# A change to a kernel

A Trainium2 kernel in raw Bass. Each change is traced through the code before it is run; then its result is given, and at the end why.

## The inputs

From the reference program:

~~~python
D_MODEL = 2048
BATCH = 1
SEQ = 256
DEPTH = 1
CTX_LEN = 256
GRID_W = 64
POOL_W = 1024
POOL_WINDOWS = (2, 4, 8, 16)
POOL_GROUP = POOL_W // len(POOL_WINDOWS)
GDN_HEADS = 8
GDN_DK = 128
GDN_DV = 128
GDN_W = GDN_HEADS * GDN_DV
CONV_W = 4
CONV_LEFT = 2
CHUNK = 64
D_FF = 5632
N_MOD = 9
EPS = 1e-6
COL_QKV = POOL_W
COL_Z = COL_QKV + 3 * GDN_W
COL_BA = COL_Z + GDN_W
IN_COLS = COL_BA + 4 * GDN_HEADS
kernel_name = "hybrid_pool_gdn_macaron_dit_block"
_drawn_inputs = setup_inputs
def setup_inputs(seed: int = 0) -> dict:
    key = jax.random.key(seed)
    ks = jax.random.split(key, 20)
    f32 = jnp.float32
    D = D_MODEL
    nrm = lambda k, s, sc: jax.random.normal(k, s, f32) * sc
    dt = jnp.exp(jax.random.uniform(ks[9], (DEPTH, 2, GDN_HEADS), f32, np.log(1e-3), np.log(1e-1)))
    return {
        "x": nrm(ks[0], (BATCH, SEQ, D), 1.0),
        "c": nrm(ks[1], (BATCH, D), 1.0),
        "ctx": nrm(ks[2], (BATCH, CTX_LEN, D), 1.0),
        "c_ctx": nrm(ks[3], (D,), 1.0),
        "w_ada": nrm(ks[4], (DEPTH, D, N_MOD * D), 0.3 * D ** -0.5),
        "b_ada": nrm(ks[5], (DEPTH, N_MOD * D), 0.01),
        "norm_g": 1.0 + nrm(ks[6], (DEPTH, 3, D), 0.05),
        "w_in": nrm(ks[7], (DEPTH, D, IN_COLS), D ** -0.5),
        "conv_w": nrm(ks[8], (DEPTH, CONV_W, 3 * GDN_W), CONV_W ** -0.5),
        "a_log": jnp.log(jax.random.uniform(ks[10], (DEPTH, 2, GDN_HEADS), f32, 1.0, 16.0)),
        "dt_bias": dt + jnp.log(-jnp.expm1(-dt)),
        "o_norm_g": 1.0 + nrm(ks[11], (DEPTH, GDN_DV), 0.05),
        "w_pool": nrm(ks[12], (DEPTH, len(POOL_WINDOWS), POOL_GROUP, POOL_GROUP), POOL_GROUP ** -0.5),
        "pool_scale": 1.0 + nrm(ks[13], (DEPTH, POOL_W), 0.1),
        "w_out": nrm(ks[14], (DEPTH, D, D), D ** -0.5),
        "ffn_w_in": nrm(ks[15], (DEPTH, 2, D, 2 * D_FF), D ** -0.5),
        "ffn_w_out": nrm(ks[16], (DEPTH, 2, D_FF, D), D_FF ** -0.5),
        "final_g": 1.0 + nrm(ks[17], (D,), 0.05),
    }
def setup_inputs(seed=0):
    import zlib
    import numpy as np
    out = dict(_drawn_inputs(seed))
    spreads = {}
    factors = {'ctx': 5.425,
     'c_ctx': 8.0,
     'b_ada': 8.0,
     'norm_g': 6.74,
     'a_log': 4.65,
     'dt_bias': 2.745,
     'o_norm_g': 8.0,
     'pool_scale': 6.762}
    for name, (base, spread) in spreads.items():
        noise = np.random.default_rng([zlib.crc32(name.encode()), seed]).standard_normal(out[name].shape)
        drawn = base * np.exp(spread * noise) if base else spread * noise
        out[name] = __import__('jax').numpy.asarray(drawn.astype(out[name].dtype))
    for name, factor in factors.items():
        out[name] = (out[name] * factor).astype(out[name].dtype)
    return out
~~~

## The kernel

This version passes the check below. Parts that the changes do not touch are left out, as marked.

~~~python
from contextlib import ExitStack
import numpy as np
import concourse.bass as bass
from concourse import mybir
F32 = mybir.dt.float32
F32R = mybir.dt.float32r
ALU = mybir.AluOpType
ACT = mybir.ActivationFunctionType
ds = bass.ds
P = 128
D = 2048
KT = D // P
SEQ = 256
# ... lines 14 to 28 left out
TILE_K = 2
# ... lines 30 to 34 left out
K_TILES = KT // TILE_K
# ... lines 36 to 44 left out
GROUP_FF = 4
GROUPS = D_FF // (GROUP_FF * P)
PAIRS = GROUP_FF // 2
N_OUT = D // TILE_N
OUT_TILES = GROUP_FF // TILE_K
UP_TILES = PAIRS * K_TILES
GROUP_TILES = UP_TILES + N_OUT * OUT_TILES
# ... lines 52 to 58 left out
T_HEADS = T_FFN1 + GROUPS * GROUP_TILES
# ... lines 60 to 62 left out
T_END = T_FFN2 + GROUPS * GROUP_TILES
def transfers(t):
    if t < 2 * GROUP_TILES:
        return TILE_K if t < 2 * UP_TILES else 1
    if T_HEADS <= t < T_POOL:
        return TILE_K
    base = T_FFN1 if t < T_HEADS else T_FFN2
    inside = base <= t and (t - base) % GROUP_TILES < UP_TILES
# ... lines 71 to 112 left out
def host_constants():
# ... lines 114 to 116 left out
    def waves(steps):
        e = np.arange(steps).astype(np.float32)[:, None] * omega
        both = np.concatenate([np.sin(e), np.cos(e)], axis=-1).astype(np.float32)
        return both.T.reshape(8, P, steps).transpose(1, 0, 2).reshape(P, -1)
    i, j = np.arange(P)[:, None], np.arange(P)[None, :]
    ident = (i == j)
    masks = [FAR * (i < j), FAR * (i > j), i <= j, i >= j, np.ones((P, P))]
    masks = np.stack([m.astype(np.float32) for m in masks], axis=1).reshape(P, -1)
    pools = []
    for w in POOL_WINDOWS:
        lo, hi = np.clip(t - w // 2, 0, SEQ - 1), np.clip(t + w // 2 - 1, 0, SEQ - 1)
        inside = (t[None, :] >= lo[:, None]) & (t[None, :] <= hi[:, None])
        m = inside / (hi - lo + 1)[:, None] - np.eye(SEQ)
        pools.append(m.T.astype(np.float32))
    pools = np.stack(pools, axis=1)
    sel = np.concatenate([i % 32 == s for s in range(2)], axis=1)
    tail = np.concatenate([sel, np.ones((P, 1)), waves(SEQ // GRID_W), waves(GRID_W), ident], axis=1)
    return {"tail": tail.astype(np.float32), "masks": masks,
            "pools": np.ascontiguousarray(pools.reshape(SEQ, -1))}
def laid_out(given):
    def features(a):
        return np.ascontiguousarray(a.reshape(SEQ, KT, P).transpose(2, 1, 0))
    def columns(a):
        return a.reshape(-1, P).T
    host = host_constants()
    cols = [columns(given[n]) for n in
            ("c", "c_ctx", "b_ada", "norm_g", "conv_w", "pool_scale", "o_norm_g", "final_g")]
    w = given["w_ada"][0, :, :3 * D].reshape(KT, P, 3, KT, P)
    first = w[:, :, 0:2].transpose(3, 0, 1, 2, 4).reshape(ADA_SS, KT, P, ADA_W)
    gate = w[:, :, 2].reshape(KT, P, ADA_GATE, ADA_W).transpose(2, 0, 1, 3)
    ada = np.concatenate([first, gate]).reshape(ADA_SS + ADA_GATE, ADA_Q, KT // ADA_Q, P, ADA_W)
    out = {"xT": features(given["x"]), "ctxT": features(given["ctx"]),
           "cols": np.ascontiguousarray(np.concatenate(cols + [host["tail"]], axis=1)),
           "ada": np.ascontiguousarray(ada.transpose(0, 1, 3, 2, 4).reshape(
               ADA_SS + ADA_GATE, ADA_Q, P, -1)),
           "masks": host["masks"], "pools": host["pools"],
           "w_out": np.ascontiguousarray(given["w_out"][0].reshape(2, KT // 2, P, KT, P).transpose(
               3, 0, 2, 1, 4).reshape(KT, 2, P, TILE))}
    assert out["cols"].shape == (P, N_COLS)
    for n in ("w_ada", "w_in", "a_log", "dt_bias", "w_pool", "ffn_w_in", "ffn_w_out"):
        out[n] = given[n]
    return out
MASKED, CUM, ONES, N_MASK = 0, 2, 4, 5
def build(nc, xT, ctxT, cols_in, ada_in_w, masks_in, pools_in, w_out_t, w_ada, w_in, a_log, dt_bias,
          w_pool, ffn_w_in, ffn_w_out, out):
    def scratch(name, shape):
        return nc.dram_tensor(name, shape, F32, kind="Internal").ap()
    d_khT, d_kd, d_vb = (scratch("d_khT", (HEADS, P, 4 * P)), scratch("d_kd", (HEADS, P, 6 * P)),
                         scratch("d_vb", (HEADS, P, 8 * P)))
    d_q, d_z, d_aq = (scratch("d_q", (HEADS, P, SEQ)), scratch("d_z", (HEADS, P, SEQ)),
                      scratch("d_aq", (HEADS, P, 4 * P)))
    d_uf = scratch("d_uf", (HEADS, P, 8, P))
    d_gc = scratch("d_gc", (2 * HEADS, NTOK))
    d_x = scratch("d_x", (HEADS, NBLK, 8, BLK, BLK))
    d_xp = scratch("d_xp", (HEADS, NBLK, 8, BLK, BLK))
    es = ExitStack()
    with es:
        def sb(name, shape, dt=F32, stack=es):
            return stack.enter_context(nc.sbuf_tensor(name, shape, dt))
        sems = {}
        def sem(name):
# ... lines 178 to 209 stand in the diff
        cols_c = cols[:, C_CONV:C_CONV + 105]
        with ExitStack() as st:
            h_ctx = sb("h_ctx", [P, KT, SEQ], stack=st)
            sg = sb("sg", [P, 2, NTOK], stack=st)
            hf = sb("hf", [P, 2, NTOK], stack=st)
            ub, sq = sg, hf
            rb = sg[:, 0, 0:SEQ]
            nacc = sb("nacc", [P, NTOK], stack=st)
            cpad = sb("cpad", [P, KT, 32], stack=st)
            arow = sb("arow", [P, 2, ADA_W], stack=st)
# ... lines 220 to 225 stand in the diff
                hth1 = sb("hth1", [P, GROUP_FF, NTOK], F32R, stack=second)
                htl1 = sb("htl1", [P, GROUP_FF, NTOK], F32R, stack=second)
            with ExitStack() as third:
                wba = sb("wba", [P, KT, N_BA], stack=third)
                wbah = sb("wbah", [P, KT, N_BA], F32R, stack=third)
# ... lines 231 to 236 stand in the diff
            u = sb("u", [P, 4, 2, SEQ], stack=mix)
            with ExitStack() as prep_only:
                rowc = sb("rowc", [P, 2, 2 * HEADS], stack=prep_only)
                baT = sb("baT", [N_BA, NTOK], stack=prep_only)
                sp_t = sb("sp_t", [P, 6, 4, 2 * HEADS], stack=prep_only)
                gct = sb("gct", [2 * HEADS, NTOK], stack=prep_only)
            LT = sb("LT", [P, BLK, BLK], stack=mix)
            XL = sb("XL", [P, BLK, BLK], stack=mix)
            XP = sb("XP", [P, BLK, BLK], stack=mix)
            tm = sb("tm", [P, BLK * BLK // 4], stack=mix)
            CX = sb("CX", [P, 8, BLK], stack=mix)
            CP = sb("CP", [P, 8, BLK], stack=mix)
            UF = sb("UF", [P, 8, P], stack=mix)
            with ExitStack() as one:
                mk = sb("mk", [P, N_MASK, P], stack=one)
                pq = sb("pq", [P, SEQ + 4], stack=one)
                pk = sb("pk", [P, 2, SEQ + 4], stack=one)
                pv = sb("pv", [P, 2, SEQ + 4], stack=one)
                kT = sb("kT", [P, 2, SEQ], stack=one)
                vT = sb("vT", [P, 2, SEQ], stack=one)
                qT = sb("qT", [P, SEQ], stack=one)
                zs = sb("zs", [P, SEQ], stack=one)
                E = sb("E", [P, 8, P], stack=one)
                gcb = sb("gcb", [P, 2, NTOK], stack=one)
                AY = sb("AY", [P, 8, P], stack=one)
                AT = sb("AT", [P, 4, P], stack=one)
                Aq = sb("Aq", [P, 4, P], stack=one)
                AqT = sb("AqT", [P, 4, P], stack=one)
                kh = sb("kh", [P, 4, P], stack=one)
                khT = sb("khT", [P, 4, P], stack=one)
                kd = sb("kd", [P, 6, P], stack=one)
                vb = sb("vb", [P, 8, P], stack=one)
                sqq = sb("sqq", [P, SEQ], stack=one)
                ssk = sb("ssk", [P, 4], stack=one)
                ssb = sb("ssb", [P, 4], stack=one)
                rs = sb("rs", [P, 4], stack=one)
            with ExitStack() as two:
                FI = sb("FI", [P, 2, 8, P], stack=two)
                GI = sb("GI", [P, 8, 2 * BLK], stack=two)
                Y32 = sb("Y32", [P, 8, BLK], stack=two)
                Y64 = sb("Y64", [P, 8, 2 * BLK], stack=two)
                s_khT = sb("s_khT", [P, 2, 4, P], stack=two)
                s_kd = sb("s_kd", [P, 2, 6, P], stack=two)
                s_vb = sb("s_vb", [P, 2, 8, P], stack=two)
                s_q = sb("s_q", [P, 2, SEQ], stack=two)
                s_z = sb("s_z", [P, 2, SEQ], stack=two)
                s_aq = sb("s_aq", [P, 2, 4, P], stack=two)
                S = sb("S", [P, 2, P], stack=two)
                o = sb("o", [P, 2, P], stack=two)
                vbp = sb("vbp", [P, 2, P], stack=two)
                vn = sb("vn", [P, 2, P], stack=two)
                yt = sb("yt", [P, SEQ], stack=two)
                osq = sb("osq", [P, 2, P], stack=two)
                oss = sb("oss", [P, 2], stack=two)
                oms = sb("oms", [P, 2], stack=two)
# ... lines 292 to 296 left out
        ada_used, arow_set, mini_done, cols_set = (
            sem("ada_used"), sem("arow_set"), sem("mini_done"), sem("cols_set"))
# ... lines 299 to 304 left out
        v_done, xh_done, x_ready = sem("v_done"), sem("xh_done"), sem("x_ready")
# ... lines 306 to 349 left out
        def tiles(r, per, t):
            return r * per + (t + 1)
# ... lines 352 to 365 left out
        def _(sp):
# ... lines 367 to 371 left out
            def load(r, per, t, src):
                sp.wait_ge(lo_done, tiles(r, per, t))
# ... lines 374 to 382 left out
            def up_source(f, r, s, p, k):
                off = s * (GROUP_FF * P) + p * 2 * P
                cols_ = slice(off, off + 2 * P) if isinstance(r, int) else ds(r * (GROUP_FF * P) + off, 2 * P)
                return w_gu_v[f][:, TILE_K * k:TILE_K * (k + 1), :, cols_]
            def down_source(f, r, s, n, k):
                off = s * GROUP_FF + k * TILE_K
                rows = slice(off, off + TILE_K) if isinstance(r, int) else ds(r * GROUP_FF + off, TILE_K)
                return w_dn_v[f][:, rows, n * TILE_N:(n + 1) * TILE_N]
            def group_loads(f, r, s, base):
                for j in range(UP_TILES):
                    load(r, GROUP_TILES, base + j, up_source(f, r, s, *divmod(j, K_TILES)))
                for j in range(N_OUT * OUT_TILES):
                    load(r, GROUP_TILES, base + UP_TILES + j, down_source(f, r, s, *divmod(j, OUT_TILES)))
            def first_load(t):
                if t < 2 * UP_TILES:
                    g, j = divmod(t, UP_TILES)
                    load(0, 0, t, up_source(0, 0, g, *divmod(j, K_TILES)))
                else:
                    g, j = divmod(t - 2 * UP_TILES, N_OUT * OUT_TILES)
                    load(0, 0, t, down_source(0, 0, g, *divmod(j, OUT_TILES)))
# ... lines 403 to 418 left out
            for t in range(13, 2 * GROUP_TILES):
# ... lines 420 to 423 left out
            with sp.Fori(0, GROUPS - 2) as r:
                group_loads(0, r, 2, 2 * GROUP_TILES)
# ... lines 426 to 499 left out
            def out_load(t):
                d, k = t % KT, t // KT
                sp.wait_ge(lo_done, tiles(0, 0, T_WOUT + t))
# ... lines 503 to 559 left out
        def _(pe):
# ... lines 561 to 604 left out
            def up_tile(f, r, t, p, k):
                pe.wait_ge(lo_done, tiles(r, GROUP_TILES, t) + RAW)
# ... lines 607 to 609 left out
            def down_block(f, r, t, n, ht_h, ht_l, ready=None):
                def part(q, kk):
                    k, a = divmod(kk, TILE_K)
                    w = slice(a * TILE_N + q * P, a * TILE_N + (q + 1) * P)
                    return product(ps[:, 4 * (n % 2) + q, 0:NT[f]], wh[:, (t + k) % HL, w],
                                   wl[:, (t + k) % HL, w], ht_h[:, kk, 0:NT[f]], ht_l[:, kk, 0:NT[f]],
                                   kk == 0, kk == GROUP_FF - 1)
                def mark(i, q, kk):
                    if q == 3 and kk % TILE_K == TILE_K - 1:
                        i.then_inc(tile_used, 1)
                    elif kk == GROUP_FF - 1:
                        i.then_inc(down_done[f], 1)
                if n == 0:
                    for k in range(OUT_TILES):
                        if ready is not None:
                            pe.wait_ge(F[f]["h_ready"], ready(k))
                        pe.wait_ge(lo_done, tiles(r, GROUP_TILES, t + k) + RAW)
                        for kk in range(TILE_K * k, TILE_K * (k + 1)):
                            for q in range(4):
                                mark(part(q, kk), q, kk)
                else:
                    pe.wait_ge(lo_done, tiles(r, GROUP_TILES, t + OUT_TILES - 1) + RAW)
                    for q in range(4):
                        for kk in range(GROUP_FF):
                            mark(part(q, kk), q, kk)
            def first_groups():
# ... lines 636 to 651 left out
                for kk in range(KT - 2 * TILE_K, KT):
                    t = kk // TILE_K
                    pe.wait_ge(lo_done, tiles(0, 0, t) + RAW)
                    pe.wait_ge(x_ready, kk + 1)
                    i = up_block(0, t, 0, kk)
                    if kk % TILE_K == TILE_K - 1:
                        i.then_inc(tile_used, 1)
                    if kk == KT - 2 * TILE_K:
                        ada_columns(ADA_SS - 1, 6)
                for pair in range(1, 2 * PAIRS):
                    free = 0 if pair % 2 else 4
                    if pair == 1:
                        pe.wait_ge(cols_set, ADA_SS)
                    else:
                        pe.wait_ge(F[0]["hf_done"], 2 * (pair - 1))
                        pe.wait_ge(cols_set, ADA_SS + 3 * (pair - 1))
                    for k in range(K_TILES):
                        up_tile(0, 0, pair * K_TILES + k, pair % 2, k)
                        hook = (pair - 1) * K_TILES + k
                        for m in GATE_QUARTERS[hook]:
                            j, q = divmod(m, ADA_Q)
                            if q == 0:
                                pe.wait_ge(F[0]["hf_done"], 2 * pair)
                                pe.wait_ge(arow_set, ADA_SS + j - 1)
                            ada_quarter(q, free + j % 2, gate_t[:, m % GATE_RING],
                                        gate_in[m % GATE_RING], 16 * (m // GATE_RING + 1))
                        for j in GATE_SUMS[hook]:
                            ada_columns(ADA_SS + j, free + 2)
                pe.wait_ge(cols_set, ADA_SS + ADA_GATE)
                for g, (ht_h, ht_l) in enumerate(((hth, htl), (hth1, htl1))):
                    for n in range(N_OUT):
                        if g == 0 and n < 2:
                            pe.wait_ge(F[0]["hf_done"], 2 * GROUP_FF - 2 + 2 * n)
                        elif n < 2:
                            pe.wait_ge(gated[0], gates(0, 0, g - 1, n + 3))
                        else:
                            pe.wait_ge(gated[0], gates(0, 0, g, n - 1))
                        down_block(0, 0, 2 * UP_TILES + (g * N_OUT + n) * OUT_TILES, n, ht_h, ht_l,
                                   lambda k: (g + 1) * GROUP_FF)
            def group(f, r, s, base, x_base=None, reduced=False):
                for p in range(PAIRS):
                    pe.wait_ge(gated[f], gates(f, r, s - 1, 3 + p))
                    if p == 1 and reduced:
                        pe.wait_ge(red_out, r + (s - PIECE_FROM))
                    for k in range(K_TILES):
                        if x_base is not None and p == 0:
                            pe.wait_ge(x_ready, x_base + 2 * k + 2)
                        up_tile(f, r, base + p * K_TILES + k, p, k)
                        if reduced and p == 0 and 1 <= k <= 4:
                            if k == 1:
                                pe.wait_ge(acc_done, steps(r, s - 1, KT))
                                pe.wait_ge(gated[f], gates(f, r, s - 1, 4))
                            i = reduce(k - 1)
                            if k == 4:
                                i.then_inc(red_pe, 1)
                for n in range(N_OUT):
                    if n < 2:
# ... lines 709 to 715 stand in the diff
                if half == 0:
                    pe.wait_ge(lo_done, tiles(0, 0, t) + RAW)
                for a in range(4 * half, 4 * half + 4):
                    w = slice(a * P, (a + 1) * P)
                    i = product(ps[:, d % 2, 0:SEQ], wh[:, t % HL, w], wl[:, t % HL, w],
                                yh[:, a, :], yl[:, a, :], a == 0, a == 7)
                if half:
                    i.then_inc(tile_used, 1)
            def out_heads(d, heads):
                t = T_WOUT + KT + d
                if heads[0] == 0:
                    pe.wait_ge(lo_done, tiles(0, 0, t) + RAW)
                    pe.wait_ge(gated[2], PER_DOWN[2] + (KT - 1 if d == 0 else KT if d < 4 else KT + d - 3))
                for a in heads:
                    pe.wait_ge(HS["y_lo"], at("y_lo", a, 1))
                    w = slice(a * P, (a + 1) * P)
                    i = product(ps[:, d % 4, 0:SEQ], wh[:, t % HL, w], wl[:, t % HL, w],
                                yh[:, 8 + a, :], yl[:, 8 + a, :], a == 0, a == 7)
                if heads[-1] == HEADS - 1:
                    i.then_inc(tile_used, 1)
            def token_tile(n, k):
                t = T_POOL + n * K_TILES + k
                if k == 0:
                    if n == 0:
                        pe.wait_ge(HS["evac_dve"], at("evac_dve", HEADS - 1, 1))
                        pe.wait_ge(HS["evac_act"], at("evac_act", HEADS - 1, 1))
                    else:
                        pe.wait_ge(HS["evac_act"], at("evac_act", HEADS - 1, 3))
                pe.wait_ge(lo_done, tiles(0, 0, t) + RAW)
                for a in range(TILE_K):
                    kk = TILE_K * k + a
                    w = slice(a * TILE_N, (a + 1) * TILE_N)
                    for q in range(SEQ // P):
                        x_ = slice(q * P, (q + 1) * P)
                        i = product(ps[:, 2 * n + q, :], xh[:, kk, x_], xl[:, kk, x_],
                                    wh[:, t % HL, w], wl[:, t % HL, w], kk == 0, kk == KT - 1)
                i.then_inc(tile_used, 1)
            def done(i, name):
                i.then_inc(HS[name], 1)
            def head_tile(h, k):
                t = T_HEADS + h * K_TILES + k
                first, last = k == 0 and h, k == K_TILES - 1
                pe.wait_ge(lo_done, tiles(0, 0, t) + RAW)
                def part(q, a):
                    kk, nt = TILE_K * k + a, (SEQ, NTOK, NTOK, SEQ)[q]
                    w = slice(a * TILE_N + q * P, a * TILE_N + (q + 1) * P)
                    return product(ps[:, q, 0:nt], wh[:, t % HL, w], wl[:, t % HL, w],
                                   xh[:, kk, 0:nt], xl[:, kk, 0:nt], kk == 0, kk == KT - 1)
                if first or last:
                    for n, q in enumerate((1, 0, 2, 3)):
                        if first and q == 0:
                            pe.wait_ge(HS["evac_dve"], at("evac_dve", h - 1, 1))
                        elif first:
                            pe.wait_ge(HS["evac_act"], at("evac_act", h - 1, q))
                        for a in range(TILE_K):
# ... lines 771 to 1033 left out
            group(0, 0, 2, 2 * GROUP_TILES)
            with pe.Fori(0, GROUPS - 3) as r:
                group(0, r, 3, 3 * GROUP_TILES, reduced=True)
# ... lines 1037 to 1067 left out
                group(1, g, 0, T_FFN2, x_base=2 * KT)
            norm(3, SEQ, 4)
        @block.scalar
        def _(act):
            fn = nc.scalar.activation
            def split(r, per, t):
                if t >= T_END:
                    return
                act.wait_ge(raw_in[t % RAW], loads(r, per, t))
                act.wait_ge(tile_used, tiles(r, per, t))
                nc.scalar.copy(wh[:, t % HL, :], raw[:, t % RAW, :]).then_inc(hi_done, 1)
            def start():
                act.dma_start(cols[:], cols_in).then_inc(cols_ready, 16)
                for b in range(2):
                    k = slice(8 * b, 8 * b + 8)
                    act.dma_start(h_lat[:, k, :], xT[:, k, :]).then_inc(x_in[b], 16)
                    act.dma_start(h_ctx[:, k, :], ctxT[:, k, :]).then_inc(x_in[2 + b], 16)
                act.wait_ge(cols_ready, 16)
                fn(cT[:], cols[:, C_C:C_C + 2 * KT], ACT.Silu).then_inc(c_silu, 1)
            def square(n, k, streams):
                if k >= 2:
                    act.wait_ge(nacc_done, (KT - 3) * n + max(1, k - 2))
                for s in range(streams):
                    i = fn(sq[:, k % 2, s * SEQ:(s + 1) * SEQ], (h_lat, h_ctx)[s][:, k, :], ACT.Square)
                i.then_inc(sq_done, 1)
            SHIFT = ((shift_c[:, 0], shift_c[:, 1]), (adac[:, 0, 0:KT], adac[:, 1, 0:KT]),
                     (adac[:, 0, 3 * KT:4 * KT],))
            def high(n, k):
                act.wait_ge(v_done, KT * n + k + 1)
                for s in range(len(SHIFT[n])):
                    c_ = slice(s * SEQ, (s + 1) * SEQ)
                    i = fn(XH[n // 2][:, k, c_], ub[:, k % 2, c_], ACT.Identity, bias=SHIFT[n][s][:, k:k + 1])
                i.then_inc(xh_done, 1)
            def load_piece(r, s, i, width):
                act.wait_ge(acc_done, steps(r, s, i - 1))
                if width == 1:
                    src = w_ada_v[:, i, ds(r * HALF + (3 * D + (s - PIECE_FROM) * HALF), HALF)]
                    act.dma_start(abuf[:, i % 2, 0, :], src).then_inc(abuf_in[i % 2], 16)
                else:
                    off = 5 * D + (s - PIECE_FROM - PIECE_BOTH) * 2 * HALF
                    src = w_ada_v[:, i, ds(r * (2 * HALF) + off, 2 * HALF)]
                    act.dma_start(abuf[:, i % 2].rearrange("p s n -> p (s n)"), src).then_inc(abuf_in[i % 2], 16)
            def hidden(f, r, s, last, p, ht_h):
                m = F[f]
                nt = NT[f]
                act.wait_ge(tile_used, last + HL)
                for b in range(2):
                    fn(sg[:, b, 0:nt], ps[:, 4 * p + b, 0:nt], ACT.Silu).then_inc(m["silu_done"], 1)
                for b in range(2):
                    act.wait_ge(m["hf_done"], r * GROUP_FF + (s * GROUP_FF + 2 * p + b + 1))
                    nc.scalar.copy(ht_h[:, 2 * p + b, 0:nt], hf[:, b, 0:nt]).then_inc(m["hh_done"], 1)
            def group(f, r, s, base, width=0, closing=None, early=None, begun=0):
                for j in range(GROUP_TILES):
                    if j >= begun:
                        split(r, GROUP_TILES, base + j + AHEAD)
# ... lines 1123 to 1129 stand in the diff
                        closing((j - UP_TILES) // OUT_TILES)
            def decay_weights():
                act.wait_ge(red_out, PIECE_BOTH + PIECE_ONE)
                act.dma_start(wba[:], w_in_v[:, :, COL_BA:COL_BA + N_BA]).then_inc(ba_in, 16)
                act.wait_ge(ba_in, 16)
                nc.scalar.copy(wbah[:], wba[:]).then_inc(ba_hi, 1)
            def squares(n, f, streams, blocks):
                for k in blocks:
                    act.wait_ge(gated[f], gates(f, 0, LAST if f < 2 else 1, 0) + (k + 1) * streams)
                    square(n, k, streams)
            def decay_prep():
                act.wait_ge(prep_dve, 1)
                act.wait_ge(rowc_in, 32)
                ba = ps[:, 7, 0:4 * N_BA].rearrange("p (t n) -> p t n", t=4)
                fn(gp[:, BETA], ba[:, :, 0:16], ACT.Sigmoid).then_inc(prep_act, 1)
                fn(rowc[:, 1, :], rowc[:, 1, :], ACT.Exp).then_inc(prep_act, 1)
                act.wait_ge(prep_dve, 2)
                fn(sp_t[:, 1], sp_t[:, 1], ACT.Exp, scale=-1.0).then_inc(prep_act, 1)
            def decay_exps():
                act.wait_ge(prep_dve, PREP_G + 2)
                sums = ps[:, 6, 0:128].rearrange("p (t n) -> p t n", t=4)
                fn(gp[:, EG], sums[:, :, 0:16], ACT.Exp).then_inc(prep_act, 1)
                fn(gp[:, EGT], sums[:, :, 16:32], ACT.Exp).then_inc(prep_act, 1)
                fn(gp[:, EKD], gp[:, EKD], ACT.Exp).then_inc(prep_act, 1)
            def decay_rows():
                act.wait_ge(prep_pe, 2)
                nc.scalar.copy(gct[:], ps[0:2 * HEADS, 7, :]).then_inc(gct_set, 1)
                act.wait_ge(gct_set, 1)
                act.dma_start(d_gc, gct[:]).then_inc(gct_out, 16)
            def done(i, name):
                i.then_inc(HS[name], 1)
            def quad(bank):
                return ps[:, bank, :].rearrange("p (q n) -> p q n", q=4)
            def evacuate(h):
                if h:
                    act.wait_ge(HS["conv"], at("conv", h - 1, 12))
                for b, dst in ((1, pk), (2, pv)):
                    act.wait_ge(HS["proj"], at("proj", h, 2 * b - 1))
                    done(nc.scalar.copy(dst[:, :, CONV_LEFT:CONV_LEFT + SEQ],
                                        ps[:, b, :].rearrange("p (s n) -> p s n", s=2)), "evac_act")
                act.wait_ge(tile_used, T_HEADS + (h + 1) * K_TILES + HL)
                if h:
                    act.wait_ge(spilled["z"], 16 * h)
                done(fn(zs[:], ps[:, 3, 0:SEQ], ACT.Silu), "evac_act")
            def prep(h, t0):
                def wait(name, k):
                    act.wait_ge(HS[name], at(name, h, k))
                def free(name):
                    if h:
                        act.wait_ge(spilled[name], 16 * h)
                split(0, 0, t0 + AHEAD)
                wait("conv", CONV_W)
                done(fn(kT[:], kT[:], ACT.Silu), "act_in")
                split(0, 0, t0 + 1 + AHEAD)
                if h == 0:
# ... lines 1185 to 1314 left out
            for t in range(2 * GROUP_TILES):
# ... lines 1316 to 1319 left out
                if t < 2 * UP_TILES and t % K_TILES == K_TILES - 1:
                    g, p = divmod(t // K_TILES, PAIRS)
                    hidden(0, 0, g, t + 1, p, (hth, hth1)[g])
            with act.Fori(0, PIECE_BOTH) as r:
                group(0, r, PIECE_FROM, PIECE_FROM * GROUP_TILES, width=1)
            with act.Fori(0, PIECE_ONE) as r:
                s = PIECE_FROM + PIECE_BOTH
                group(0, r, s, s * GROUP_TILES, width=2)
            group(0, 0, LAST, LAST * GROUP_TILES, closing=lambda b: squares(1, 0, 2, range(4 * b, 4 * b + 4)),
# ... lines 1329 to 1370 left out
            with act.Fori(0, GROUPS - 2) as r:
                group(1, r, 1, T_FFN2 + GROUP_TILES)
            group(1, 0, LAST, T_FFN2 + LAST * GROUP_TILES, closing=lambda b: squares(3, 1, 1, range(4 * b, 4 * b + 4)))
# ... lines 1374 to 1377 left out
        def _(dve):
            V = nc.vector
            tt, ts, stt = V.tensor_tensor, V.tensor_scalar, V.scalar_tensor_tensor
            def split(r, per, t):
                if t >= T_END:
                    return
                dve.wait_ge(hi_done, tiles(r, per, t))
                tt(wl[:, t % HL, :], raw[:, t % RAW, :], wh[:, t % HL, :].bitcast(F32), ALU.subtract
                   ).then_inc(lo_done, 1)
            def start():
# ... lines 1388 to 1392 left out
                ts(b1[:], cols[:, C_B + KT:C_B + 2 * KT], 1.0, None, ALU.add).then_inc(cpad_set, 1)
# ... lines 1394 to 1399 left out
            def first_columns(i):
                dve.wait_ge(mini_done, i + 1)
                ts(shift_c[:, :, i], ps[:, 6, 0:2], cols[:, C_B + i:C_B + i + 1], None, ALU.add)
                ts(scale_c[:, 0:2, i], ps[:, 6, 2:4], b1[:, i:i + 1], cols[:, C_G + i:C_G + i + 1],
                   ALU.add, ALU.mult).then_inc(cols_set, 1)
            def gate_columns(j, bank):
                dve.wait_ge(mini_done, ADA_SS + j + 1)
                for b in range(2):
                    k = 2 * j + b
                    i = ts(gate_c[:, :, k], ps[:, bank, 2 * b:2 * b + 2],
# ... lines 1410 to 1415 left out
            SHIFT = ((shift_c[:, 0], shift_c[:, 1]), (adac[:, 0, 0:KT], adac[:, 1, 0:KT]),
                     (adac[:, 0, 3 * KT:4 * KT],))
            def scaled(n, k, bank):
# ... lines 1419 to 1422 left out
                for s, c in enumerate(SCALE[n]):
                    c_ = slice(s * SEQ, (s + 1) * SEQ)
                    i = stt(ub[:, k % 2, c_], (h_lat, h_ctx)[s][:, k, :], scale_c[:, c, k:k + 1],
# ... lines 1426 to 1464 left out
                    if i == 0:
                        n = ts(acc[:, b, :], src, c_, None, ALU.mult)
                    else:
                        n = stt(acc[:, b, :], src, c_, acc[:, b, :], ALU.mult, ALU.add)
                    n.then_inc(acc_done, 1)
            def modulations():
                dve.wait_ge(red_out, PIECE_BOTH + PIECE_ONE)
                b_ = C_B + 3 * KT
                tt(adac[:, 0, :], adac[:, 0, :], cols[:, b_:b_ + MOD_COLS], ALU.add).then_inc(bias_done, 1)
                tt(adac[:, 1, 0:2 * KT], adac[:, 1, 0:2 * KT], cols[:, b_:b_ + 2 * KT], ALU.add).then_inc(bias_done, 1)
                dve.wait_ge(bias_done, 2)
                for n, s, m, g in ((2, 0, KT, 1), (3, 1, KT, 1), (4, 0, 4 * KT, 2)):
                    stt(scale_c[:, n, :], adac[:, s, m:m + KT], 1.0, cols[:, C_G + g * KT:C_G + (g + 1) * KT],
                        ALU.add, ALU.mult)
                ts(gate8[:], adac[:, 0, 5 * KT:6 * KT], 0.5, None, ALU.mult).then_inc(scale_done, 1)
                dve.wait_ge(scale_done, 1)
            def hidden(f, r, s, p, ht_h, ht_l):
                m = F[f]
                nt = NT[f]
                n = s * GROUP_FF + 2 * p + 1
                for b in range(2):
                    dve.wait_ge(m["silu_done"], r * GROUP_FF + (n + b))
                    tt(hf[:, b, 0:nt], sg[:, b, 0:nt], ps[:, 4 * p + 2 + b, 0:nt], ALU.mult
                       ).then_inc(m["hf_done"], 1)
                for b in range(2):
                    dve.wait_ge(m["hh_done"], r * GROUP_FF + (n + b))
                    tt(ht_l[:, 2 * p + b, 0:nt], hf[:, b, 0:nt], ht_h[:, 2 * p + b, 0:nt].bitcast(F32),
                       ALU.subtract).then_inc(m["h_ready"], 1)
            GATE = ((gate_c[:, 0], gate_c[:, 1]), (gate8,), (adac[:, 0, 2 * KT:3 * KT],))
            def gate_out(f, r, s, n, used):
                dve.wait_ge(gated[f], gates(f, r, s - 1, n + 1))
                for q in range(TILE_N // P):
                    if q < 3:
                        dve.wait_ge(down_done[f], r * (3 * N_OUT) + (3 * (s * N_OUT + n) + q + 1))
                    else:
                        dve.wait_ge(tile_used, used + HL)
                    add_block(f, n * (TILE_N // P) + q, 4 * (n % 2) + q)
            def add_block(f, k, bank):
                for s_, g in enumerate(GATE[f]):
                    h_ = (h_lat, h_ctx)[s_][:, k, :]
                    stt(h_, ps[:, bank, s_ * SEQ:(s_ + 1) * SEQ], g[:, k:k + 1], h_,
                        ALU.mult, ALU.add).then_inc(gated[f], 1)
            def decay_weights():
                dve.wait_ge(ba_hi, 1)
                tt(wbal[:], wba[:], wbah[:].bitcast(F32), ALU.subtract).then_inc(ba_split, 1)
            def group(f, r, s, base, evac=False, width=0, then=None, late=None, begun=0):
                for j in range(GROUP_TILES):
                    if j >= begun:
                        split(r, GROUP_TILES, base + j + AHEAD)
                    if j == 5 and evac:
                        reduced(r, s)
                    if width and 5 <= j < 5 + KT:
                        piece(r, s, j - 5, width)
                    if j == 5 and then is not None:
                        then()
# ... lines 1520 to 1526 stand in the diff
                dve.wait_ge(ba_done, 1)
                V.tensor_copy(baT[:], ps[0:N_BA, 4, :]).then_inc(bat_set, 1)
            def decay_prep():
                n = [0]
                def link(i):
                    n[0] += 1
                    i.then_inc(prep_dve, 1)
                    dve.wait_ge(prep_dve, n[0])
                ba = ps[:, 7, 0:4 * N_BA].rearrange("p (t n) -> p t n", t=4)
                xg, e, r_, s2, q_, m = (sp_t[:, i] for i in range(6))
                dve.wait_ge(ba_done, 2)
                dve.wait_ge(rowc_in, 32)
                link(tt(xg, ba[:, :, 16:32], bc(rowc[:, 0, :], 4), ALU.add))
                link(stt(e, xg, -1.0, xg, ALU.mult, ALU.max))
                dve.wait_ge(prep_act, 3)
                link(ts(r_, e, 2.0, None, ALU.add))
                link(V.reciprocal(r_, r_))
                link(tt(e, e, r_, ALU.mult))
                link(tt(s2, e, e, ALU.mult))
                link(ts(q_, s2, 1.0 / 15, None, ALU.mult))
                for o_ in (13, 11, 9, 7, 5, 3):
                    link(stt(q_, q_, 1.0 / o_, s2, ALU.add, ALU.mult))
                link(stt(q_, q_, 1.0, e, ALU.add, ALU.mult))
                link(ts(m, xg, 0.0, None, ALU.max))
                link(stt(q_, q_, 2.0, m, ALU.mult, ALU.add))
                link(stt(gp[:, G], q_, -1.0, bc(rowc[:, 1, :], 4), ALU.mult, ALU.mult))
                assert n[0] == PREP_G
            def decay_sums():
                dve.wait_ge(prep_pe, 1)
                sums = ps[:, 6, 0:128].rearrange("p (t n) -> p t n", t=4)
                V.tensor_copy(gp[:, GC], sums[:, :, 0:16]).then_inc(prep_dve, 1)
                dve.wait_ge(prep_dve, PREP_G + 1)
                tt(gp[:, EKD], sums[:, :, 16:32], gp[:, GC], ALU.subtract).then_inc(prep_dve, 1)
            def decay_rest():
                dve.wait_ge(prep_act, 6)
                stt(gp[:, NBEG], gp[:, BETA], -1.0, gp[:, EG], ALU.mult, ALU.mult).then_inc(prep_dve, 1)
                dve.wait_ge(prep_dve, PREP_G + 3)
            def done(i, name):
                i.then_inc(HS[name], 1)
            def evacuate(h):
                dve.wait_ge(HS["proj"], at("proj", h, 2))
                if h:
                    dve.wait_ge(HS["conv"], at("conv", h - 1, 12))
                done(V.tensor_copy(pq[:, CONV_LEFT:CONV_LEFT + SEQ], ps[:, 0, 0:SEQ]), "evac_dve")
            def conv(h, n):
                def wait(name, k):
                    dve.wait_ge(HS[name], at(name, h, k))
                def free(name, k):
                    if h:
                        dve.wait_ge(HS[name], at(name, h - 1, k))
                buf, dst, c_ = ((pk, kT, 1), (pv, vT, 2), (pq, qT, 0))[n]
                if n < 2:
                    wait("evac_act", n + 1)
                    free(("pe_k", "pe_v")[n], 1)
                else:
# ... lines 1582 to 1806 left out
            for t in range(K_TILES - 1, 2 * GROUP_TILES):
                split(0, 0, t + AHEAD)
                if t < 2 * UP_TILES and t % K_TILES == K_TILES - 1:
                    g, p = divmod(t // K_TILES, PAIRS)
                    hidden(0, 0, g, p, (hth, hth1)[g], (htl, htl1)[g])
                if K_TILES <= t < 2 * UP_TILES:
# ... lines 1813 to 1820 left out
                if t >= 2 * UP_TILES and t % OUT_TILES == 0:
                    if t == 2 * UP_TILES:
                        dve.wait_ge(cols_set, ADA_SS + ADA_GATE)
                    g, n = divmod((t - 2 * UP_TILES) // OUT_TILES, N_OUT)
                    gate_out(0, 0, g, n, t + 2)
            group(0, 0, 2, 2 * GROUP_TILES, width=1)
            with dve.Fori(0, 3) as r:
                group(0, r, 3, 3 * GROUP_TILES, evac=True, width=1)
            group(0, 0, 6, 6 * GROUP_TILES, evac=True, width=2)
            with dve.Fori(0, 3) as r:
                group(0, r, 7, 7 * GROUP_TILES, evac=True, width=2)
            group(0, 0, LAST, LAST * GROUP_TILES, evac=True, then=modulations, late=decay_weights)
# ... lines 1833 to 1861 left out
            with dve.Fori(0, GROUPS - 2) as r:
                group(1, r, 1, T_FFN2 + GROUP_TILES)
            group(1, 0, LAST, T_FFN2 + LAST * GROUP_TILES)
# ... lines 1865 to 1872 left out
        def _(pool):
            tt = nc.gpsimd.tensor_tensor
            def norm(n, nt):
# ... lines 1876 to 1884 left out
                tt(n_rstd[:, 0:nt // P], n_ms[:, 0:nt // P], mhalf[:, 0:nt // P], ALU.pow).then_inc(rstd_done, 1)
            def power(dst, src, n, name):
                tt(dst, src, mhalf[:, 0:n], ALU.pow).then_inc(HS[name], 1)
# ... lines 1888 to 1951 left out
            nc.gpsimd.memset(mhalf[:], -0.5).then_inc(half_set, 1)
# ... lines 1953 to 2001 left out
~~~

## The check

Each version is built for the chip and then run in the instruction-level simulator with its race detector on. The run must end, and the outputs must be finite and agree with the reference within bounds. A version can fail by a data race, a semaphore race, a deadlock, NaN or inf, wrong values, a read of memory that it has not written, or a refusal by the build. The simulator fills memory that was never written with NaN and refuses most reads of bytes that still belong to an earlier tile.

## Change 1, to the kernel above

~~~diff
--- before.py
+++ after.py
@@ -178,32 +178,33 @@
             sems[name] = es.enter_context(nc.semaphore(name))
             return sems[name]
         ps = es.enter_context(nc.psum_tensor("ps", [P, 8, 512], F32))
+        shift_c = sb("shift_c", [P, 2, KT])
+        mhalf = sb("mhalf", [P, 8])
         with ExitStack() as both:
             xh = sb("xh", [P, KT, NTOK], F32R, stack=both)
             xl = sb("xl", [P, KT, NTOK], F32R, stack=both)
+            b1 = sb("b1", [P, KT], stack=both)
         yh = sb("yh", [P, KT, SEQ], F32R)
         yl = sb("yl", [P, KT, SEQ], F32R)
         with ExitStack() as pooling:
             pg = sb("pg", [P, 2, 4, SEQ], stack=pooling)
             wp = sb("wp", [P, 4, 2, POOL_GROUP], stack=pooling)
+        sb("apart2", [P, KT])
         x2h = sb("x2h", [P, KT, SEQ], F32R)
         x2l = sb("x2l", [P, KT, SEQ], F32R)
         XH, XLO = (xh, x2h), (xl, x2l)
         h_lat = sb("h_lat", [P, KT, SEQ])
         raw = sb("raw", [P, RAW, TILE])
+        scale_c = sb("scale_c", [P, 5, KT])
+        gate_c = sb("gate_c", [P, 2, KT])
         wh = sb("wh", [P, HL, TILE], F32R)
         wl = sb("wl", [P, HL, TILE], F32R)
         cols = sb("cols", [P, N_COLS])
         cT = sb("cT", [P, 2 * KT])
-        b1 = sb("b1", [P, KT])
-        shift_c = sb("shift_c", [P, 2, KT])
-        scale_c = sb("scale_c", [P, 5, KT])
-        gate_c = sb("gate_c", [P, 2, KT])
         gate8 = sb("gate8", [P, KT])
         adac = sb("adac", [P, 2, MOD_COLS])
         n_ms = sb("n_ms", [P, 4])
         n_rstd = sb("n_rstd", [P, 4])
-        mhalf = sb("mhalf", [P, 8])
         ident = cols[:, C_IDENT:C_IDENT + P]
         ones = cols[:, C_ONE:C_ONE + 1]
         sel = cols[:, C_SEL:C_SEL + 2]
@@ -220,6 +221,10 @@
             with ExitStack() as first:
                 ada_t = sb("ada_t", [P, ADA_RING, KT // ADA_Q, ADA_W], stack=first)
                 gate_t = sb("gate_t", [P, GATE_RING, KT // ADA_Q, ADA_W], stack=first)
+            with ExitStack() as later:
+                sb("apart", [P, KT], stack=later)
+                hth2 = sb("hth2", [P, GROUP_FF, SEQ], F32R, stack=later)
+                htl2 = sb("htl2", [P, GROUP_FF, SEQ], F32R, stack=later)
             hth = sb("hth", [P, GROUP_FF, NTOK], F32R, stack=st)
             htl = sb("htl", [P, GROUP_FF, NTOK], F32R, stack=st)
             with ExitStack() as second:
@@ -231,6 +236,7 @@
                 wbal = sb("wbal", [P, KT, N_BA], F32R, stack=third)
             acc = sb("acc", [P, 2, HALF], stack=st)
             abuf = sb("abuf", [P, 2, 2, HALF], stack=st)
+        HTH, HTL = (hth, hth2), (htl, htl2)
         with ExitStack() as mix:
             gp = sb("gp", [P, 7, 4, 2 * HEADS], stack=mix)
             qadd = sb("qadd", [P, HEADS, 2], stack=mix)
@@ -709,7 +715,7 @@
                         pe.wait_ge(F[f]["hf_done"], r * GROUP_FF + (s * GROUP_FF + 2 * (n + 1)))
                     else:
                         pe.wait_ge(gated[f], gates(f, r, s, n - 1))
-                    down_block(f, r, base + UP_TILES + n * OUT_TILES, n, hth, htl,
+                    down_block(f, r, base + UP_TILES + n * OUT_TILES, n, HTH[f], HTL[f],
                                (lambda k: r * GROUP_FF + (s * GROUP_FF + TILE_K * (k + 1))) if n == 0 else None)
             def out_half(d, k, half):
                 t = T_WOUT + k * KT + d
@@ -1123,7 +1129,7 @@
                     if width and 3 <= j < 3 + KT:
                         load_piece(r, s, j - 3, width)
                     if j in (K_TILES - 1, 2 * K_TILES - 1):
-                        hidden(f, r, s, tiles(r, GROUP_TILES, base + j), j // K_TILES, hth)
+                        hidden(f, r, s, tiles(r, GROUP_TILES, base + j), j // K_TILES, HTH[f])
                     if early is not None and j == 10:
                         early()
                     if closing is not None and j >= UP_TILES and j % OUT_TILES == 0:
@@ -1520,7 +1526,7 @@
                     if j == 13 and late is not None:
                         late()
                     if j in (K_TILES - 1, 2 * K_TILES - 1):
-                        hidden(f, r, s, j // K_TILES, hth, htl)
+                        hidden(f, r, s, j // K_TILES, HTH[f], HTL[f])
                     elif j >= UP_TILES and j % OUT_TILES == 0:
                         gate_out(f, r, s, (j - UP_TILES) // OUT_TILES, tiles(r, GROUP_TILES, base + j + 1))
             def decay_turn():
~~~

### Trace

**Step 1. The hunks in order.**
- Top allocation: `shift_c` (2·16·4 = 128 B per partition) and `mhalf` (8·4 = 32 B) move to the front. `b1` (64 B) moves into `both`, after `xh` and `xl`. An unnamed-in-use 64 B `apart2` goes before `x2h`. `scale_c` (320 B) and `gate_c` (128 B) move between `raw` and `wh`.
- Inside `st`, after `first` closes: `later` holds `apart` (64 B), `hth2` and `htl2` (4·256·4 = 4096 B each), then closes before `hth`.
- `HTH, HTL` tuples are built after `st`.
- PE `group`, ACT `group` and DVE `group` index `HTH[f]`, `HTL[f]`. No semaphore, bank or wait changes.

**Step 2. Addresses of the first region.** Let B be the byte after `mhalf`. `xh` is 16·512·4 = 32768 B at B, `xl` at B+32768, `b1` at B+65536 to B+65600. `both` closes, so the next allocation starts at B again. `yh` and `yl` are 16384 B each, to B+32768. `pg` is 8192 B; `wp` is 4·2·POOL_GROUP·4 with POOL_GROUP = 256, that is 8192 B; `pooling` ends at B+49152 and closes. `apart2` takes B+32768 to B+32832, `x2h` B+32832 to B+49216, `x2l` B+49216 to B+65600. `h_lat` then starts at B+65600.

Does `h_lat` fall on `b1`? Its DMA `act.dma_start(h_lat[:, k, :], ...)` runs at the very start, so an overlap would be a live one. Without `apart2` it would start at B+65536, exactly on `b1`. With the 64 B spacer it begins where `b1` ends.

**Step 3. `b1` against `x2l`.** `b1` now shares bytes with the last 16 columns of `x2l[:, 15]`. `b1` is written by `ts(b1[:], ...)` in DVE `start` and read by `ts(scale_c[:, 0:2, i], ps[:, 6, 2:4], b1[:, i:i + 1], ...)`. Those reads belong to `first_columns`, and the PE passes `pe.wait_ge(cols_set, ADA_SS)` before pair 1 of FFN1. Does `x2l` get written before then? `XLO = (xl, x2l)` with the printed index form `XH[n // 2]` puts n = 0, 1 in the first pair, and n = 2, the norm before FFN2, in the second. The x2 writes therefore follow FFN1 and the mixer, chained through `cols_set`, `gated[0]`, the heads and `w_out`. `xl` stops at B+65536, so no low split of norm 0 or 1 touches `b1`. The body of `gate_columns` is partly left out, but it is FFN1 work too, since the DVE itself waits `cols_set, ADA_SS + ADA_GATE` before the first `gate_out`. The two lifetimes stay apart.

**Step 4. `x2h` and `x2l` shifted by 64 B.** `x2h` now runs 64 B into bytes that `x2l` formerly covered, B+49152 to B+49216; these belong to `xl`. ACT `high` writes `x2h` where DVE once wrote low parts. Which older accesses remain? Among them are PE reads of `xl` in `head_tile` and `token_tile`, DVE writes of `xl`, and the pooling reads of `pg` and `wp` below. All the PE reads precede the `w_out` products in the PE stream, since `out_half` consumes the pooled result in `yh`. The Trainium skill states that MATMULs start and complete in program order, so an increment on a `w_out` matmul covers them. `high` runs after `act.wait_ge(v_done, KT * n + k + 1)`, and for n = 2 the values come from `h_lat` after `gated[2]`. That chain reaches back past every old use, including DVE's own old writes. `apart2` itself is never accessed.

**Step 5. The moved unshared tensors.** `shift_c`, `mhalf`, `scale_c` and `gate_c` are on `es`, so nothing reuses their bytes. `mhalf` is still filled by `nc.gpsimd.memset(mhalf[:], -0.5).then_inc(half_set, 1)`; `shift_c` and `scale_c` by `first_columns` and `modulations`. Names are unchanged, so the readers see the same writers. Offsets remain multiples of 32 B, legal for fp32 by the element alignment rule.

**Step 6. Space.** On `es`, 64 B (`b1`) leaves and 64 B (`apart2`) enters; the rest is a permutation. In `st`, `later` peaks at 8256 B where `hth` plus `htl` take 16384 B from the same start. The peak does not grow, and the base of `st` and `mix` stays put up to allocator rounding.

**Step 7. Addresses of `hth2`, `htl2`.** Let C be the base after `arow` and whatever follows it. `ada_t` starts at C; `apart` is C to C+64; `hth2` C+64 to C+4160; `htl2` C+4160 to C+8256. Then `hth` is C to C+8192 and `htl` C+8192 to C+16384. So `hth2` lies inside `hth`, and `htl2` ends 64 B inside `htl`. Could both pairs be live? `f = 0` never uses `hth2`; `f = 1` uses `hth2` only. FFN1 ends before the mixer, FFN2 begins after. Inside FFN2 the two new buffers are disjoint.

**Step 8. Does every user agree on the name?** In FFN2, ACT writes `nc.scalar.copy(ht_h[:, 2 * p + b, 0:nt], hf[:, b, 0:nt])` with `HTH[1]`; DVE reads it under the same name and writes `HTL[1]` with `h_ready`; PE reads both in `down_block`, behind `pe.wait_ge(F[f]["h_ready"], ready(k))`. For s = 0, k = 0 the wait is `r*4 + 2`, slots 0 and 1; for k = 1 it is `r*4 + 4`, slots 2 and 3. All four slots are written by p = 0, 1 with b = 0, 1. Shapes: `0:NT[f]`. `NT` is left out; `norm(3, SEQ, 4)` and the one-stream `GATE[1]` show FFN2 carries only latent tokens, 256 columns, which the last dimension holds. The explicit `(hth, hth1)` uses are all with f = 0.

Reuse between groups: group s+1 writes slot 0 after `act.wait_ge(tile_used, last + HL)`, whose tiles follow the previous group's down blocks in PE order. The protocol is the one for a single pair of buffers and `hth2` is a single pair too.

**Step 9. `hth2` over the mixer's buffers.** FFN2 with `hth` touched alternate KiBs of C to C+16384; now C+64 to C+8256 is filled densely, so some bytes are newly written, and `htl2` (DVE) falls where ACT wrote before. These bytes held members of `mix`, `one` or `two`; exact members depend on `BLK` and `ADA_W`, which are left out. Is an old access still open? The spilled `one` tiles go to DRAM and phase two reloads them; scan operands feed PE products whose result becomes `yh[:, 8 + a, :]`, and `out_heads` waits `HS["y_lo"]` for every head before the final `w_out` sums. FFN2's up tiles need `x_ready` built on those sums. First writes to `hth2` come later still, after the first pair's tiles. The waits of the left-out spill lines are not visible, yet `sg` and `hf` in FFN2 already rely on the mixer being finished.

**Step 10. Operands.** `hth2` and `htl2` are F32R in SBUF, contiguous over 256 columns, partition start 0, like the old slices. `.bitcast(F32)` keeps the element size. `HTH` is assigned at build time before the engine closures run; `later` nests in LIFO order.

**Step 11. Weighing.** No fault was found. The riskiest new access is `b1` beside `h_lat`; the line `sb("apart2", [P, KT])` closes it by exactly 64 B. Next is the dense `htl2` over old mixer bytes, closed by `pe.wait_ge(HS["y_lo"], at("y_lo", a, 1))` ahead of the residual that FFN2 needs. The forecast is a pass; the remaining doubt is a race from a left-out access in the mixer, or allocator rounding.

Verdict before the run: it passes the check (chance of passing: 88 in 100).

### Result

The version passed the check. It also gave the right result on a Trainium2 chip.

## Why change 1 passed

A near version failed with a data race:

~~~text
RaceCondition: Single-core race (core 0)
READ(b1) without proper synchronization with prior op WRITE(xl) which is DVE instruction #29, but this READ is only synchronized with DVE instructions through #28.
Prior Instruction I-12331 : DVE TensorScalarPtr wait:S[xh_done]>=1 out=[dt.float32r@xl_set:[[8192, 128], [1, 256]]] in=[dt.float32@sg_set:[[1024, 128], [1, 256]], dt.float32@shift_c_set:[[32, 128], [1, 1]], dt.float32@xh_set:[[8192, 128], [1, 256]]] op0=AluOpType.add reverse0=False op1=AluOpType.subtract reverse1=False apply_transpose=False is_tensor_scalar_addr=False is_scalar_tensor_tensor=True is_tensor_tensor_scan=False negate_second_output=False 
[cut]
~~~

From that version to this one:

~~~diff
--- before.py
+++ after.py
@@ -184,4 +184,5 @@
             xh = sb("xh", [P, KT, NTOK], F32R, stack=both)
             xl = sb("xl", [P, KT, NTOK], F32R, stack=both)
+            b1 = sb("b1", [P, KT], stack=both)
         yh = sb("yh", [P, KT, SEQ], F32R)
         yl = sb("yl", [P, KT, SEQ], F32R)
@@ -189,5 +190,5 @@
             pg = sb("pg", [P, 2, 4, SEQ], stack=pooling)
             wp = sb("wp", [P, 4, 2, POOL_GROUP], stack=pooling)
-        b1 = sb("b1", [P, KT])
+        sb("apart2", [P, KT])
         x2h = sb("x2h", [P, KT, SEQ], F32R)
         x2l = sb("x2l", [P, KT, SEQ], F32R)
~~~

`b1` is the delicate move. In this version it sits in `both` behind `xh` and `xl`, each 16·512·4 = 32768 B, so with B the byte after `mhalf` it takes B+65536 to B+65600, past all of `xl`.

In the near version `b1` followed the closed `pooling` stack. `yh` and `yl` end at B+32768, where `xl` begins, so `b1` lay on `xl[:, 0, 0:16]`, all 64 B of it. DVE wrote the first low block there, the message's `out=[dt.float32r@xl_set:[[8192, 128], [1, 256]]]`. The later `READ(b1)`, likely the `b1[:, i:i + 1]` operand in `first_columns`, was ordered only through DVE #28, while the write was #29. Ordering alone would not restore the values: the write covers all 16 columns.

`b1 = sb("b1", [P, KT], stack=both)` removes that overlap. `sb("apart2", [P, KT])` moves `x2l`'s end to B+65600, so `h_lat`, loaded from the start, begins where `b1` ends. `b1` now overlaps only the tail of `x2l`, the low half for norm 2, after FFN1.

The deciding rule is that shared bytes need disjoint, ordered lifetimes; the message shows the missing order. The Trainium skill's VectorE page agrees that queue order does not make a same-engine read-after-write safe.

The trace in hindsight. The forecast was right. Step 3 decided it: `xl` stops at B+65536, so norms 0 and 1 cannot touch `b1`; step 2 closed `h_lat`.

Step 4 is false. "shifted by 64 B" is 64 + 160 = 224 B in absolute terms, since `shift_c` (128 B) and `mhalf` (32 B) now precede the region. So "B+49152 to B+49216" should be B+48992 to B+49216 for the old `x2l` bytes that `x2h` now covers. Its conclusion is unaffected.

Steps 3, 8 and 9 leaned in part on left-out lines: the rest of `gate_columns`, `NT`, and the mixer's members and spills. The passing run settles the doubts about a mixer race and allocator rounding for this version.

To carry over. When a small tensor moves into a region that several closed stacks reuse, add up its byte range against every tenant and check that its lifetime is disjoint from, and ordered with, that of each tenant it shares bytes with, even on the same engine. A spacer that looks unused may be what keeps the next tensor off those bytes.
